# A change to a kernel

A Trainium2 kernel in raw Bass. Each change is traced through the code before it is run; then its result is given, and at the end why.

## The inputs

From the reference program:

~~~python
D_MODEL = 1024
BATCH = 1
SEQ = 512
DEPTH = 1
RMS_EPS = 1e-6
N_MOD = 6
POOL_WINDOWS = (2, 4, 8, 16)
POOL_WIDTH = D_MODEL // 2
POOL_GROUP = POOL_WIDTH // len(POOL_WINDOWS)
MLA_HEADS = 8
QK_NOPE = D_MODEL // 16
QK_ROPE = D_MODEL // 32
V_HEAD = D_MODEL // 16
Q_LORA = D_MODEL // 4
KV_LORA = D_MODEL // 8
ROPE_THETA = 10000.0
Q_BLOCK = 128
MLA_WIDTH = MLA_HEADS * V_HEAD
IN_WIDTH = POOL_WIDTH + Q_LORA + KV_LORA + QK_ROPE + 2 * D_MODEL
PEER_HEADS = 8
PEER_KEYS = 128
PEER_EXPERTS = PEER_KEYS * PEER_KEYS
PEER_QUERY = 256
PEER_TOPK = 16
PEER_CHUNK = 128
kernel_name = "hybrid_pool_mla_peer_block"
_drawn_inputs = setup_inputs
def setup_inputs(seed: int = 0) -> dict:
    key = jax.random.key(seed)
    ks = jax.random.split(key, 24)
    L, D = DEPTH, D_MODEL
    def nrm(k, shape, scale):
        return jax.random.normal(k, shape, jnp.float32) * scale
    def gain(k, shape):
        return 1.0 + nrm(k, shape, 0.01)
    return {
        "x": nrm(ks[0], (BATCH, SEQ, D), 1.0),
        "c": nrm(ks[1], (BATCH, D), 1.0),
        "w_ada": nrm(ks[2], (L, D, N_MOD * D), 0.5 * D ** -0.5),
        "b_ada": nrm(ks[3], (L, N_MOD * D), 0.01),
        "g_pre1": gain(ks[4], (L, D)),
        "g_post1": gain(ks[5], (L, D)),
        "w_in": nrm(ks[6], (L, D, IN_WIDTH), D ** -0.5),
        "w_pool_group": nrm(ks[7], (L, len(POOL_WINDOWS), POOL_GROUP, POOL_GROUP), POOL_GROUP ** -0.5),
        "pool_scale": 1.0 + nrm(ks[8], (L, POOL_WIDTH), 0.1),
        "w_pool_o": nrm(ks[9], (L, POOL_WIDTH, D), POOL_WIDTH ** -0.5),
        "g_q_lat": gain(ks[10], (L, Q_LORA)),
        "w_q_up": nrm(ks[11], (L, Q_LORA, MLA_HEADS * (QK_NOPE + QK_ROPE)), Q_LORA ** -0.5),
        "g_kv_lat": gain(ks[12], (L, KV_LORA)),
        "w_kv_up": nrm(ks[13], (L, KV_LORA, MLA_HEADS * (QK_NOPE + V_HEAD)), KV_LORA ** -0.5),
        "w_mla_o": nrm(ks[14], (L, MLA_WIDTH, D), MLA_WIDTH ** -0.5),
        "w_out": nrm(ks[15], (L, D, D), D ** -0.5),
        "g_pre2": gain(ks[16], (L, D)),
        "g_post2": gain(ks[17], (L, D)),
        "w_query": nrm(ks[18], (L, D, PEER_HEADS * PEER_QUERY), D ** -0.5),
        "sub_keys1": nrm(ks[19], (L, PEER_HEADS, PEER_KEYS, PEER_QUERY // 2), (PEER_QUERY // 2) ** -0.5),
        "sub_keys2": nrm(ks[20], (L, PEER_HEADS, PEER_KEYS, PEER_QUERY // 2), (PEER_QUERY // 2) ** -0.5),
        "expert_u": nrm(ks[21], (L, PEER_EXPERTS, D), D ** -0.5),
        "expert_v": nrm(ks[22], (L, PEER_EXPERTS, D), 0.1),
    }
def setup_inputs(seed=0):
    import zlib
    import numpy as np
    out = dict(_drawn_inputs(seed))
    spreads = {}
    factors = {'g_pre1': 3.284, 'g_post1': 3.279, 'g_q_lat': 8.0, 'g_kv_lat': 6.67, 'g_post2': 8.0}
    for name, (base, spread) in spreads.items():
        noise = np.random.default_rng([zlib.crc32(name.encode()), seed]).standard_normal(out[name].shape)
        drawn = base * np.exp(spread * noise) if base else spread * noise
        out[name] = __import__('jax').numpy.asarray(drawn.astype(out[name].dtype))
    for name, factor in factors.items():
        out[name] = (out[name] * factor).astype(out[name].dtype)
    return out
~~~

## The kernel

This version passes the check below. Parts that the changes do not touch are left out, as marked.

~~~python
from contextlib import ExitStack
import concourse.bass as bass
from concourse import mybir
F32 = mybir.dt.float32
F32R = mybir.dt.float32r
BF16 = mybir.dt.bfloat16
U32 = mybir.dt.uint32
ALU = mybir.AluOpType
ACT = mybir.ActivationFunctionType
AX_X = mybir.AxisListType.X
P = 128
SEQ, D = 512, 1024
NT, ND = SEQ // P, D // P
HALF = 512
# ... lines 15 to 17 left out
HEADS, NOPE, VH = 8, 64, 64
# ... lines 19 to 21 left out
RH, TOPK, KEYS = 8, 16, 128
SIDES = 2 * RH
NEG = -3.0e38
KH = 2
ADA_FIRST, ADA_ATT, ADA_MERGE = 4, 4, 4
W_IN = 0
W_MERGE = W_IN + 2 * KH
W_OUT = W_MERGE + 2 * 6
W_QUERY = W_OUT + 2 * KH
# ... lines 31 to 33 left out
STREAM += [("W", i) for i in range(W_IN + KH, W_MERGE)]
STREAM += [("A", KH * ADA_FIRST + i) for i in range(KH * ADA_ATT)]
STREAM += [("W", W_MERGE), ("W", W_MERGE + 1)]
for _t in range(KH * ADA_MERGE):
    STREAM += [("A", KH * (ADA_FIRST + ADA_ATT) + _t), ("W", W_MERGE + 2 + _t)]
STREAM += [("W", i) for i in range(W_MERGE + 2 + KH * ADA_MERGE, N_W)]
PLACE = {block: j for j, block in enumerate(STREAM)}
SHIFT1, SCALE1, GATE1, SHIFT2, SCALE2, GATE2 = range(6)
CHUNKS = [(SCALE1, 0), (SHIFT1, 0), (SCALE1, 1), (SHIFT1, 1)]
CHUNKS += [(vec, half) for vec in (GATE1, SHIFT2, SCALE2, GATE2) for half in range(2)]
PAIRS = KEYS // 2
QUADS = 4
TURNS = P // (4 * QUADS)
E_FIRST, E_BETWEEN, E_BESIDE, E_TAIL = 6, 4, TURNS // 2, 6
# ... lines 48 to 53 stand in the diff
def build(nc, x, c_col, b_ada, g_pre1, g_post1, g_pre2, g_post2, g_q, g_kv, wstream, w_q_up, w_kv_up,
          w_group, pool_scale, keys, pool_band, rope_cos, rope_sin, ident_in, mask_in, iota_in,
          expert_u, expert_v, out):
    g_scratch = nc.dram_tensor("g_scratch", (KEYS, KEYS, SEQ), F32, kind="Internal").ap()
    h_scratch = nc.dram_tensor("h_scratch", (P, NT * D), F32, kind="Internal").ap()
    act_scratch = nc.dram_tensor("act_scratch", (EARLY, P, 2 * SEQ), F32, kind="Internal").ap()
    base = (nc.sbuf_base + 31) // 32 * 32
    ctx = ExitStack()
    with ctx:
        def sem(name):
            return ctx.enter_context(nc.semaphore(name))
        def at(name, kb, shape, dt=F32):
            return nc.alloc_sbuf_tensor_at(name, shape, dt, offset=base + int(kb * 1024))
        bank = [ctx.enter_context(nc.psum_tensor(f"bank{i}", [P, HALF], F32)) for i in range(8)]
        h = at("h", 0, [P, NT, D])
        mod = at("mod", 16, [P, 6, D])
        ident = at("ident", 40, [P, P])
        iota = at("iota", 40.5, [P, P])
        stat = at("stat", 41, [P, 96])
        SS1, SSL, SSZ, SSH, SSY = 0, 8, 16, 24, 32
# ... lines 74 to 78 left out
        xh = at("xh", 42, [P, ND, SEQ], F32R)
        xl = at("xl", 58, [P, ND, SEQ], F32R)
        ring = at("ring", 74, [P, RING, 4, HALF])
        w2 = at("w2", 98, [P, 2, 2, 4, HALF], F32R)
# ... lines 83 to 98 left out
        xT = at("xT", 186.5, [P, ND, SEQ])
        squares = at("squares", 146.5, [P, 4, D])
        ypT = at("ypT", 146.5, [P, 2, POOL_G, SEQ], F32R)
        oT = at("oT", 162.5, [P, 2, 4, SEQ], F32R)
        wkvu = at("wkvu", 162.5, [P, HEADS * (NOPE + VH)])
        wqu = at("wqu", 166.5, [P, 2, HEADS * QK])
        latT = at("latT", 172.5, [P, 3, SEQ])
        xrow = at("xrow", 178.5, [P, 2, D])
        vv = at("vv", 178.5, [P, NT, HEADS, VH])
        osb = at("osb", 186.5, [P, HEADS, VH])
        mx = at("mx", 188.5, [P, 2, SEQ])
        qs = at("qs", 188.5, [P, 2, HEADS, QK])
        rtmp = at("rtmp", 194.5, [P, 2, HEADS, ROPE])
        pr = at("pr", 188.5, [P, 2, HALF])
        prT = at("prT", 192.5, [P, 2, 4, P])
        lat = at("lat", 196.5, [P, NT, LAT])
# ... lines 115 to 121 stand in the diff
        best_c = at("best_c", 146.5, [P, RH, TOPK], U32)
        best_ab = at("best_ab", 147, [P, 2, RH, TOPK], U32)
        best_abf = at("best_abf", 148, [P, 2, RH, TOPK])
# ... lines 125 to 127 left out
        picksT = at("picksT", 152, [P, 3, SEQ])
        top_v = at("top_v", 195, [P, NT, SIDES, TOPK])
        top_if = at("top_if", 199, [P, NT, SIDES, TOPK])
# ... lines 131 to 133 left out
        raw_u = at("raw_u", 0, [P, 2, 2, D])
        u_part = at("u_part", 171, [P, 2, 2, ND, P], F32R)
        gel = at("gel", 187, [P, 2, 2, SEQ])
        raw_v = at("raw_v", 74, [P, 2, 2, D])
        v_part = at("v_part", 90, [P, 2, 2, 2, D], F32R)
        w_part = at("w_part", 122, [P, 2, 2, 2, SEQ], F32R)
        yacc = at("yacc", 138, [P, NT, D])
# ... lines 141 to 143 left out
        squares3 = at("squares3", 74, [P, 4, D])
# ... lines 145 to 155 left out
        s_half = sem("half_used")
# ... lines 157 to 159 left out
        s_mod = sem("mod_chunk")
        s_whi2 = sem("weight_high")
        s_wlo2 = sem("weight_low")
        s_sq = sem("squares_summed")
        s_var = sem("variance")
        s_std = sem("std")
        s_r1 = sem("rstd1")
        s_xs = sem("x_scaled")
        s_x1tr = sem("x_rows_transposed")
        s_xraw = sem("xT_read")
# ... lines 170 to 175 stand in the diff
        s_xp = sem("xpool_psum")
        s_xps = sem("xpool_ready")
        s_lp = sem("lat_psum")
# ... lines 179 to 202 left out
        s_o = sem("att_o_rows")
        s_otr = sem("att_o_transposed")
        s_oTh = sem("oT_high")
        s_oT = sem("oT_ready")
# ... lines 207 to 213 left out
        s_z = sem("out_psum")
        s_zs = sem("out_rows")
        s_h1 = sem("h_updated")
# ... lines 217 to 219 left out
        s_scr = sem("scores_psum")
# ... lines 221 to 231 left out
        s_hin = sem("h_back")
        s_spill = [sem(f"early_gelu_stored{i}") for i in range(2)]
        s_al = [sem(f"early_gelu_back{i}") for i in range(2)]
        s_ul = [sem(f"u_loaded{i}") for i in range(2)]
        s_vl = [sem(f"v_loaded{i}") for i in range(2)]
        s_gl = [sem(f"g_loaded{i}") for i in range(2)]
        s_uhi = sem("u_high")
# ... lines 239 to 247 left out
        s_yd = sem("y_added")
# ... lines 249 to 252 left out
        freed = []
        def two(signal, value):
            halves = sum(1 for x in freed if x[0] is s_half)
            freed.extend([(s_half, halves + 1), (signal, value)])
        two(s_xp, NT)
        two(s_lp, NT)
        for c in range(2):
# ... lines 260 to 267 stand in the diff
        SCORE_BANK = (0, 1, 6)
        ADA_BANK = [4, 5, 6, 7] + [7] * ADA_ATT + [4, 5, 6, 7]
        ATT_ADA = 4 * KH + 2
        STEPS = UNITS + 6
        def read_prT(engine, copy, w):
            n = w // HEADS + 1
# ... lines 274 to 276 left out
            copy(prT[:, w % 2, 0:n, :], bank[2 + w % 2][:, 0:n * P].rearrange("p (k t) -> p k t", k=n)
# ... lines 278 to 280 left out
        def _(sp):
# ... lines 282 to 286 left out
            sp.dma_start(mod[0:1, 0:2, :], b_ada[0:2, :].unsqueeze(0)).then_inc(s_bias, 16)
            def early_tables():
                sp.dma_start(gcol[:], g_pre1).then_inc(s_gc, 16)
                sp.dma_start(ga[:, 0, :], g_pre2.to_broadcast([P, D])).then_inc(s_g1, 16)
                sp.dma_start(ga[:, 1, :], g_post1.to_broadcast([P, D])).then_inc(s_g1, 16)
# ... lines 292 to 299 left out
            for j, (kind, b) in enumerate(STREAM):
# ... lines 301 to 309 left out
                if (kind, b) == ("A", KH * ADA_FIRST + RING - 1):
                    sp.wait_ge(s_zero, 2)
                    sp.dma_start(mod[0:1, 2:6, :], b_ada[2:6, :].unsqueeze(0)).then_inc(s_bias, 16)
                if (kind, b) == ("W", W_MERGE + 2):
                    sp.wait_ge(s_mod, ADA_FIRST + 2)
                    sp.dma_start(ga[:, 1, :], g_post2.to_broadcast([P, D])).then_inc(s_g2, 16)
                if (kind, b) == ("W", W_QUERY + 1):
                    sp.wait_ge(s_mod, len(CHUNKS))
                    sp.dma_start(key_sb[:], keys).then_inc(s_key, 16)
            sp.wait_ge(s_h1, NT)
            sp.dma_start(h_scratch, h[:].rearrange("p i n -> p (i n)")).then_inc(s_hout, 16)
            sp.wait_ge(s_hout, 16)
            sp.wait_ge(s_xn, NT)
            def load_u(n, s):
                sp.dma_start(raw_u[:, s, :, :], expert_u[bass.ds(n, 1)].rearrange("o p e n -> (o p) e n")
                             ).then_inc(s_ul[s], 16)
            def early_pair(n, s):
# ... lines 327 to 329 left out
                sp.dma_start(act_scratch[bass.ds(n, 1)].rearrange("o p n -> (o p) n"),
                             gel[:, s, :, :].rearrange("p e n -> p (e n)")).then_inc(s_spill[s], 16)
# ... lines 332 to 367 left out
            with sp.Fori(0, FULL // 2 - 1) as it:
                for s in range(2):
                    sp.wait_ge(s_ulo, it * 4 + (2 * (EARLY + s) + 2))
# ... lines 371 to 379 left out
            sp.wait_ge(s_ulo, 2 * PAIRS)
            sp.wait_ge(s_hout, 16)
            sp.dma_start(h[:].rearrange("p i n -> p (i n)"), h_scratch).then_inc(s_hin, 16)
# ... lines 383 to 393 left out
        def _(pool):
            nc.gpsimd.memset(ones[:], 1.0)
            nc.gpsimd.memset(mod[:, 0:2, :], 0.0).then_inc(s_zero, 1)
            def low_weight(b):
                pool.wait_ge(s_whi2, b + 1)
                nc.gpsimd.tensor_tensor(w2[:, b % 2, 1, :, :], ring[:, PLACE["W", b] % RING, :, :],
                                        w2[:, b % 2, 0, :, :].bitcast(F32), ALU.subtract).then_inc(s_wlo2, 1)
            for b in range(N_W):
# ... lines 402 to 407 stand in the diff
                hi, lo = (u_part[:, e, r, :, :].rearrange("p k n -> p (k n)") for r in (0, 1))
                nc.gpsimd.tensor_tensor(lo, raw_u[:, s, e, :], hi.bitcast(F32), ALU.subtract).then_inc(s_ulo, 1)
            def low_v(j, s):
                for e in range(2):
                    pool.wait_ge(s_vhi, j * 2 + (e + 1))
                    nc.gpsimd.tensor_tensor(v_part[:, s, e, 1, :], raw_v[:, s, e, :],
                                            v_part[:, s, e, 0, :].bitcast(F32), ALU.subtract).then_inc(s_vlo, 1)
            with pool.Fori(0, EARLY // 2) as it:
# ... lines 416 to 431 stand in the diff
                    low_v(it * 2 + (FULL + s), s)
        @block.scalar
        def _(act):
# ... lines 435 to 437 left out
            def high_weight(b):
                j = PLACE["W", b]
                act.wait_ge(s_ring[j % RING], 16 * (j // RING + 1))
                if b >= 2:
                    act.wait_ge(*freed[b - 2])
                a.activation(w2[:, b % 2, 0, :, :], ring[:, j % RING, :, :], ACT.Copy).then_inc(s_whi2, 1)
            def high_x(i, n, b0=4):
                act.wait_ge(s_xtr, n)
                for b in range(2):
                    last = a.activation(xh[:, 4 * b:4 * b + 4, i * P:(i + 1) * P],
                                        bank[b0 + 2 * (i % 2) + b][:].rearrange("p (k t) -> p k t", k=4), ACT.Copy)
                last.then_inc(s_xT, 1)
# ... lines 450 to 452 left out
            last.then_inc(s_sq, 1)
            act.wait_ge(s_var, 1)
            a.activation(stat[:, SS1:SS1 + 4], stat[:, SS1:SS1 + 4], ACT.Sqrt).then_inc(s_std, 1)
# ... lines 456 to 466 left out
            def high_x1(d):
                act.wait_ge(s_xm, d + 1)
                a.activation(xh[:, d, :], xT[:, d, :], ACT.Copy).then_inc(s_x1h, 1)
# ... lines 470 to 486 left out
            for i in range(NT):
                act.wait_ge(s_xp, i + 1)
                a.activation(xpool[:, i, :], bank[i][:], ACT.Copy).then_inc(s_xps, 1)
            high_weight(3)
            for i in range(NT):
                act.wait_ge(s_lat, i + 1)
                a.activation(squares[:, i, 0:Q_LORA], lat[:, i, 0:Q_LORA], ACT.Square,
                             accum_out=stat[:, SSL + i:SSL + i + 1])
                last = a.activation(squares[:, i, Q_LORA:Q_LORA + KV_LORA], lat[:, i, Q_LORA:Q_LORA + KV_LORA],
                                    ACT.Square, accum_out=stat[:, SSL + NT + i:SSL + NT + i + 1])
            last.then_inc(s_sq, 1)
            act.wait_ge(s_var, 2)
            a.activation(stat[:, SSL:SSL + 2 * NT], stat[:, SSL:SSL + 2 * NT], ACT.Sqrt).then_inc(s_std, 1)
            for g in range(POOL_G):
                act.wait_ge(s_yp, g + 1)
                a.activation(ypT[:, 0, g, :], bank[2 + g % 2][:], ACT.Copy, scale=psc[:, g:g + 1]).then_inc(s_yph, 1)
            for i in range(NT):
                act.wait_ge(s_ltr, i + 1)
                a.activation(latT[:, :, i * P:(i + 1) * P],
                             bank[4 + i][:, 0:3 * P].rearrange("p (k t) -> p k t", k=3), ACT.Copy).then_inc(s_latT, 1)
# ... lines 507 to 527 left out
            for u in range(STEPS):
                if u < UNITS:
                    n = (u // HEADS + 1) * P
# ... lines 531 to 533 left out
                    a.activation(pr[:, u % 2, 0:n], bank[SCORE_BANK[u % 3]][:, 0:n], ACT.Exp,
                                 bias=nmax[:, u:u + 1], accum_out=rsum[:, u:u + 1]).then_inc(s_exp, 1)
                w = u - 2
                if 0 <= w < UNITS and w % 2 == 0:
                    read_prT(act, lambda o, i_: a.activation(o, i_, ACT.Copy), w)
# ... lines 539 to 545 stand in the diff
                    high_weight(W_MERGE)
            high_weight(W_MERGE + 1)
            b = W_MERGE + 2
            for c in range(2):
                for g in range(2):
                    high_weight(b)
# ... lines 552 to 556 left out
                    high_weight(b + 1)
                    b += 2
                high_weight(b)
                high_weight(b + 1)
# ... lines 561 to 593 stand in the diff
                        act.wait_ge(s_scr, 4 * (n - 1) + m + 1)
                    a.activation(qT[:, m, :], bank[m][:], ACT.Copy).then_inc(s_qT, 1)
# ... lines 596 to 606 stand in the diff
            def early_tile(n, s, e, loads, stored):
                if e == 0 and stored is not None:
                    act.wait_ge(s_spill[s], stored)
                gelu(n * 2 + e, s, e)
                high_u(n * 2 + (e + 2), 1 - s, e, loads)
            def early_pair(it16, n, s, n0):
                for e in range(2):
                    early_tile(n, s, e, it16 + 8 * n0 + (16 if s == 0 else 32), it16 + 8 * n0)
            def early_pairs(n0, count):
# ... lines 616 to 624 stand in the diff
            def picks_exp(i):
                act.wait_ge(s_bv, i + 1)
                a.activation(gexp[:, 1, :, :], gexp[:, 0, :, :], ACT.Exp).then_inc(s_ge, 1)
# ... lines 628 to 631 left out
            for i in range(NT):
# ... lines 633 to 636 left out
                with act.Fori(0, E_BESIDE // 2) as it:
                    for s in range(2):
                        for e in range(2):
# ... lines 640 to 642 left out
                            for q in range(QUADS):
                                act.wait_ge(s_gmm, it * (4 * QUADS) +
                                            (QUADS + (i * TURNS + turn) * QUADS + q + 1))
                                a.activation(gate_t[:, :, bass.ds(it * (16 * QUADS) + (turn * 4 * QUADS + 4 * q), 4)],
                                             bank[q][:].rearrange("p (t k) -> p k t", t=4),
                                             ACT.Copy).then_inc(s_gev, 1)
# ... lines 649 to 656 left out
            def high_v(j, s, loads):
                act.wait_ge(s_vl[s], loads)
                for e in range(2):
                    a.activation(v_part[:, s, e, 0, :], raw_v[:, s, e, :], ACT.Copy).then_inc(s_vhi, 1)
# ... lines 661 to 678 stand in the diff
                full_pair(it * 2 + 2, 0, it * 16 + (8 * EARLY + 32), it * 16 + 32, it * (2 * YJ) + 2 * YJ)
            full_pair(FULL - 1, 1, None, 8 * FULL + 16, YJ * (FULL - 1))
            with act.Fori(0, EARLY // 2 - 1) as it:
                for s in range(2):
# ... lines 683 to 685 left out
                    act.wait_ge(s_y, j * YJ)
                    high_v(j + 1, 1 - s, it * 16 + (8 * FULL + (16 if s == 0 else 32)))
            for e in range(2):
                high_w(PAIRS - 2, 0, e)
            act.wait_ge(s_y, YJ * (PAIRS - 2))
# ... lines 691 to 702 stand in the diff
            count = [0]
            def link(ins):
                count[0] += 1
                ins.then_inc(s_chain, 1)
                dve.wait_ge(s_chain, count[0])
            def rstd(col, n, width, stage, signal=None):
                dve.wait_ge(s_sq, stage)
                for k, w in enumerate(width):
                    last = v.tensor_scalar(stat[:, col + n * k:col + n * (k + 1)], stat[:, col + n * k:col + n * (k + 1)],
                                           1.0 / w, EPS, ALU.mult, ALU.add)
                last.then_inc(s_var, 1)
                dve.wait_ge(s_std, stage)
                m = n * len(width)
                last = v.reciprocal(stat[:, col:col + m], stat[:, col:col + m])
                if signal is None:
                    link(last)
                else:
                    last.then_inc(signal, 1)
            def scaled(o, rows, r, g):
                return v.scalar_tensor_tensor(o, rows, r, g, ALU.mult, ALU.mult)
# ... lines 723 to 725 left out
            def ada_piece(i, k):
                q, kh = divmod(i, KH)
# ... lines 728 to 746 left out
            def ada_column(q):
# ... lines 748 to 751 left out
                if vec == SCALE1:
                    v.scalar_tensor_tensor(mcol[:, 0, cols], p, 1.0, gcol[:, cols], ALU.add, ALU.mult
                                           ).then_inc(s_mod, 1)
                else:
                    v.tensor_copy(mcol[:, 1, cols], p).then_inc(s_mod, 1)
            def ada_back(q):
# ... lines 758 to 767 left out
                last.then_inc(s_mod, 1)
            def low_x(i, n, b0=4):
                dve.wait_ge(s_xT, n)
                for b in range(2):
                    k = slice(4 * b, 4 * b + 4)
                    last = v.tensor_tensor(xl[:, k, i * P:(i + 1) * P],
                                           bank[b0 + 2 * (i % 2) + b][:].rearrange("p (k t) -> p k t", k=4),
                                           xh[:, k, i * P:(i + 1) * P].bitcast(F32), ALU.subtract)
                last.then_inc(s_xl, 1)
# ... lines 777 to 779 left out
            for c in range(2):
# ... lines 781 to 786 left out
                dve.wait_ge(s_mod, 2 * c + 2)
                dve.wait_ge(s_xraw, NT)
                def low_x1(d):
                    dve.wait_ge(s_x1h, d + 1)
                    v.tensor_tensor(xl[:, d, :], xT[:, d, :], xh[:, d, :].bitcast(F32), ALU.subtract).then_inc(s_x1l, 1)
                for d in range(4 * c, 4 * c + 4):
                    v.tensor_scalar(xT[:, d, :], xT[:, d, :], mcol[:, 0, d:d + 1], mcol[:, 1, d:d + 1],
                                    ALU.mult, ALU.add).then_inc(s_xm, 1)
# ... lines 795 to 814 left out
            for i in range(NT):
                scaled(lat[:, i, 0:Q_LORA], lat[:, i, 0:Q_LORA], stat[:, SSL + i:SSL + i + 1], gq[:])
                scaled(lat[:, i, Q_LORA:Q_LORA + KV_LORA], lat[:, i, Q_LORA:Q_LORA + KV_LORA],
                       stat[:, SSL + NT + i:SSL + NT + i + 1], gkv[:]).then_inc(s_ln, 1)
# ... lines 819 to 829 left out
            def kv_rows(i):
# ... lines 831 to 844 left out
                rotate(qs[:, i % 2, :, NOPE:QK], i, HEADS).then_inc(s_rot, 1)
# ... lines 846 to 858 left out
            for u in range(STEPS):
                if u < 4 * KH * ADA_ATT:
                    ada_piece(KH * ADA_FIRST + u // 4, u % 4)
                if u >= ATT_ADA + 2 and (u - ATT_ADA - 2) % (4 * KH) == 0:
                    ada_back(ADA_FIRST + (u - ATT_ADA - 2) // (4 * KH))
                if u < UNITS:
                    i = u // HEADS
# ... lines 866 to 868 left out
                    link(v.tensor_tensor(diag, diag, mask[:], ALU.add))
# ... lines 870 to 874 left out
                if u >= HEADS + 2 and (u - HEADS - 2) % HEADS == 0:
                    i = (u - HEADS - 2) // HEADS
                    dve.wait_ge(s_exp, HEADS * (i + 1))
                    link(v.reciprocal(rinv[:, 8 * i:8 * i + 8], rsum[:, 8 * i:8 * i + 8]))
# ... lines 879 to 891 stand in the diff
                for _ in range(4 - c):
                    ada_block(a0)
                    a0 += 1
                for g, s in ((0, s_ya), (1, s_yb)):
                    for i in range(NT):
# ... lines 897 to 902 left out
                        else:
                            link(last)
                            dve.wait_ge(s_yad, NT * c + i + 1)
                            v.tensor_tensor(sg[:, c, i, :], sg[:, c, i, :], r, ALU.add).then_inc(s_mg, 1)
                    if c == 0 and g == 0:
                        ada_block(a0)
                        a0 += 1
            for i in range(NT):
                low_x(i, i + 1, 0)
# ... lines 912 to 930 stand in the diff
                    for k in range(n):
                        last = v.max(vals(k)[:, lo:hi], src(k))
                    link(last)
                    for k in range(n):
                        last = v.max_index(idx(k)[:, lo:hi], vals(k)[:, lo:hi], src(k))
                    link(last)
                    if part == 0:
                        for k in range(n):
                            last = v.match_replace(src(k), vals(k)[:, lo:hi], src(k), NEG)
                        link(last)
            for n in range(4):
                sides = [(m % 2) * RH + 2 * n + m // 2 for m in range(4)]
                for m in range(4):
                    dve.wait_ge(s_scr, 4 * n + m + 1)
# ... lines 945 to 953 left out
            dve.wait_ge(s_top, SIDES)
            def spread(t, dim):
                return t.unsqueeze(dim).to_broadcast([P, RH, TOPK, TOPK])
            for i in range(NT):
# ... lines 958 to 982 left out
                with dve.Fori(0, E_BESIDE // 2) as it:
                    for turn in range(4):
                        for q in range(QUADS):
                            dve.wait_ge(s_gmm, it * (4 * QUADS) + ((i * TURNS + turn) * QUADS + q + 1))
                            for t in range(4):
                                def col(r):
# ... lines 989 to 994 left out
            def weigh(j, s, act_rows, loads, early_loads=None, add=None):
                dve.wait_ge(s_gl[s], loads)
                if early_loads is not None:
                    dve.wait_ge(s_al[s], early_loads)
                for e in range(2):
                    if early_loads is None:
                        dve.wait_ge(s_gelu, j * 2 + (2 * EARLY + e + 1))
# ... lines 1002 to 1012 left out
            def adder(j):
                def add(r):
                    dve.wait_ge(s_y, j * YJ + (r + 1))
                    o = yacc[:, r // 2, (r % 2) * HALF:(r % 2 + 1) * HALF]
                    v.tensor_tensor(o, bank[r % YB][:], o, ALU.add).then_inc(s_yd, 1)
                return add
            dve.wait_ge(s_gmm, QUADS * (1 + NT * TURNS))
            link(v.memset(yacc[:], 0.0))
            v.sem_inc(s_yd, YB)
            weigh(0, 0, gel, 16)
            with dve.Fori(0, FULL // 2 - 1) as it:
                weigh(it * 2 + 1, 1, gel, it * 16 + 16, add=adder(it * 2))
                weigh(it * 2 + 2, 0, gel, it * 16 + 32, add=adder(it * 2 + 1))
            weigh(FULL - 1, 1, gel, 8 * FULL, add=adder(FULL - 2))
            with dve.Fori(0, EARLY // 2) as it:
# ... lines 1028 to 1040 stand in the diff
                return nc.tensor.matmul(o, l, r, start=bool(first), stop=bool(last))
            def split(b):
                pe.wait_ge(s_wlo2, b + 1)
            PASSES = ((0, 0), (0, 1), (1, 0))
            def ada_sum(q):
                pe.wait_ge(s_ada, KH * (q + 1))
                vec, half = CHUNKS[q]
                m = mod[:, vec, half * HALF:(half + 1) * HALF]
                matmul(bank[ADA_BANK[q]][:], ones[:], m, True, True).then_inc(s_adp, 1)
            def ada_sum_columns(q):
                pe.wait_ge(s_ada, KH * (q + 1))
                vec, half = CHUNKS[q]
                for k in range(4):
                    col = half * HALF + k * P
                    last = matmul(bank[ADA_BANK[q]][:, 4 * q + k:4 * q + k + 1], mod[:, vec, col:col + P],
# ... lines 1056 to 1067 left out
            def project(b0, banks, signal, n=HALF):
                for kh in range(KH):
                    split(b0 + kh)
                    for i in range(NT):
                        for k in range(4):
                            for r, (xp, wp) in enumerate(PASSES):
                                last = matmul(bank[banks + i][:, 0:n],
                                              (xl if xp else xh)[:, 4 * kh + k, i * P:(i + 1) * P],
                                              w2[:, (b0 + kh) % 2, wp, k, 0:n], kh + k + r == 0,
                                              kh and k == 3 and r == 2)
                        if kh:
                            last.then_inc(signal, 1)
                    if not kh:
                        last.then_inc(s_half, 1)
            pe.wait_ge(s_zero, 1)
            pe.wait_ge(s_xraw, NT)
            for kh in range(KH):
# ... lines 1085 to 1087 left out
                for k in range(4):
                    pe.wait_ge(s_x1l, 4 * kh + k + 1)
# ... lines 1090 to 1095 left out
                if not kh:
                    last.then_inc(s_half, 1)
# ... lines 1098 to 1164 left out
            for u in range(STEPS):
                if u >= ATT_ADA and (u - ATT_ADA) % (4 * KH) == 0:
                    q = ADA_FIRST + (u - ATT_ADA) // (4 * KH)
                    if q > ADA_FIRST:
                        pe.wait_ge(s_mod, q)
                    ada_sum(q)
                if u < UNITS:
                    i, hd = divmod(u, HEADS)
                    if u >= 3:
                        pe.wait_ge(s_exp, u - 2)
                    matmul(bank[SCORE_BANK[u % 3]][:, 0:(i + 1) * P], QT[:, hd, i * P:(i + 1) * P],
                           KT[:, hd, 0:(i + 1) * P], True, True).then_inc(s_sc, 1)
                w = u - 2
                if 0 <= w < UNITS:
# ... lines 1179 to 1181 left out
                    for k in range(w // HEADS + 1):
                        last = nc.tensor.transpose(bank[2 + w % 2][:, k * P:(k + 1) * P],
                                                   pr[:, w % 2, k * P:(k + 1) * P], ident[:])
                    last.then_inc(s_ptr, 1)
                w = u - 3
# ... lines 1187 to 1205 stand in the diff
                if c:
                    pe.wait_ge(s_yad, NT)
                project(W_MERGE + 6 * c, 0, s_gp)
                if c:
                    pe.wait_ge(s_mg, NT)
                else:
                    pe.wait_ge(s_oT, NT)
                    pe.wait_ge(s_mod, ADA_FIRST + ADA_ATT)
                project(W_MERGE + 6 * c + 2, 4, s_gp)
                for g, (src, signal) in enumerate(((ypT, s_ya), (oT, s_yb))):
                    b = W_MERGE + 6 * c + 4 + g
                    split(b)
                    for i in range(NT):
                        pe.wait_ge(s_sg, 2 * NT * c + NT * g + i + 1)
                        for k in range(4):
                            for r, (xp, wp) in enumerate(PASSES):
                                last = matmul(bank[4 * g + i][:], src[:, xp, k, i * P:(i + 1) * P],
                                              w2[:, b % 2, wp, k, :], k + r == 0, k == 3 and r == 2)
# ... lines 1224 to 1228 left out
                if i == 0:
                    pe.wait_ge(s_yad, 2 * NT)
                transpose_rows(lambda k: sg[:, k // 4, i, (k % 4) * P:(k % 4 + 1) * P], 2 * (i % 2)).then_inc(s_xtr, 1)
# ... lines 1232 to 1241 stand in the diff
                    pe.wait_ge(s_xl, NT + i - 1)
                transpose_rows(row_blocks(zz[:, i, :]), 4 + 2 * (i % 2)).then_inc(s_xtr, 1)
            pe.wait_ge(s_xl, 2 * NT)
            def score(n):
                for m in range(4):
# ... lines 1247 to 1250 left out
                    for i in range(NT):
                        last = matmul(bank[4 + m][:, i * P:(i + 1) * P], qT[:, m, i * P:(i + 1) * P],
                                      key_sb[:, side, :], True, True)
                    last.then_inc(s_scr, 1)
            for n in range(4):
                for kh in range(KH):
# ... lines 1257 to 1268 left out
                    if not kh:
                        last.then_inc(s_half, 1)
# ... lines 1271 to 1285 left out
            pe.wait_ge(s_scs, SIDES)
# ... lines 1287 to 1311 left out
            def combine(j, s):
                pe.wait_ge(s_wlo, j * 2 + 2)
                pe.wait_ge(s_vlo, j * 2 + 2)
                for r in range(YJ):
                    pe.wait_ge(s_yd, j * YJ + (r + 1))
                    b = bank[r % YB]
                    tok = slice((r // 2) * P, (r // 2 + 1) * P)
                    col = slice((r % 2) * HALF, (r % 2 + 1) * HALF)
# ... lines 1320 to 1339 left out
def kernel(**inputs):
# ... lines 1341 to 1345 left out
    def blocks(w, n_chunks=None):
        rows, cols = w.shape
        b = w.reshape(rows // HALF, 4, P, cols // HALF, HALF).transpose(3, 0, 2, 1, 4)
        return b.reshape(cols // HALF, rows // HALF, P, 4 * HALF)
    def stream():
        ada = blocks(a["w_ada"][0])
        w_in = a["w_in"][0]
        pool_w = blocks(w_in[:, 0:HALF])
        lat_w = np.zeros((D, HALF), w_in.dtype)
        lat_w[:, 0:LAT] = w_in[:, HALF:HALF + LAT]
        gates = blocks(w_in[:, HALF + LAT:])
        pool_o, mla_o = blocks(a["w_pool_o"][0]), blocks(a["w_mla_o"][0])
        modulation = np.concatenate([ada[2 * vec + half] for vec, half in CHUNKS])
# ... lines 1359 to 1365 stand in the diff
        band = np.zeros((P, 3, POOL_G, P), f)
        for g, w in enumerate((2, 4, 8, 16)):
            for t in range(P):
# ... lines 1369 to 1375 left out
        ang = np.arange(SEQ, dtype=f)[:, None] * inv[None, :].astype(f)
# ... lines 1377 to 1403 left out
    for name, v in ins:
        v = np.ascontiguousarray(v)
        arrays[f"in_{name}"] = v
        args.append(nc.dram_tensor(f"in_{name}", v.shape, mybir.dt.from_np(v.dtype), kind="ExternalInput").ap())
    args.append(nc.dram_tensor("out_0", (SEQ, D), F32, kind="ExternalOutput").ap())
# ... lines 1409 to 1411 left out
~~~

## The check

Each version is built for the chip and then run in the instruction-level simulator with its race detector on. The run must end, and the outputs must be finite and agree with the reference within bounds. A version can fail by a data race, a semaphore race, a deadlock, NaN or inf, wrong values, a read of memory that it has not written, or a refusal by the build. The simulator fills memory that was never written with NaN and refuses most reads of bytes that still belong to an earlier tile.

## Change 1, to the kernel above

~~~diff
--- before.py
+++ after.py
@@ -48,6 +48,8 @@
 GOUT = 8
 EARLY = E_FIRST + (NT - 1) * E_BETWEEN + NT * E_BESIDE + E_TAIL
 FULL = PAIRS - EARLY
+OUT_ORDER = [(0, 0), (1, 0), (0, 1), (2, 0), (1, 1), (3, 0), (2, 1), (3, 1)]
+OUT_DONE = [max(OUT_ORDER.index((i, c)) for c in range(2)) + 1 for i in range(NT)]
 UNITS = NT * HEADS
 YJ = NT * 2
 YB = 4
@@ -115,7 +117,7 @@
         sg = at("sg", 178.5, [P, 3, NT, HALF])
         zz = at("zz", 146.5, [P, NT, D])
         squares2 = at("squares2", 162.5, [P, 4, D])
-        qT = at("qT", 170, [P, 4, SEQ])
+        qT = at("qT", 16, [P, 4, SEQ])
         scores = at("scores", 138, [P, NT, SIDES, KEYS])
         cand = at("cand", 138, [P, RH, TOPK, TOPK])
         best_v = at("best_v", 146, [P, RH, TOPK])
@@ -170,6 +172,7 @@
         s_xm = sem("xT_modulated")
         s_x1h = sem("x1_high")
         s_x1l = sem("x1_low")
+        s_x2 = sem("h_scaled")
         s_xn = sem("x_normed")
         s_xtr = sem("x_transposed")
         s_xT = sem("xT_ready")
@@ -260,8 +263,9 @@
             two(s_gp, NT * (2 * c + 1))
             two(s_gp, NT * (2 * c + 2))
             freed += [(s_ya, NT * (c + 1)), (s_yb, NT * (c + 1))]
-        for c in range(2):
-            two(s_z, NT * (c + 1))
+        for _ in range(2):
+            freed.append((s_half, sum(1 for x in freed if x[0] is s_half) + 1))
+        freed += [(s_z, OUT_ORDER.index((NT - 1, c)) + 1) for c in range(2)]
         for n in range(4):
             two(s_q, 4 * (n + 1))
         assert len(freed) == N_W
@@ -402,6 +406,10 @@
                 if b == W_MERGE:
                     pool.wait_ge(s_ktr, NT)
                     nc.gpsimd.memset(mod[:, 2:6, :], 0.0).then_inc(s_zero, 1)
+                if b == W_QUERY:
+                    for i in range(NT - 1):
+                        pool.wait_ge(s_x2, i + 1)
+                        nc.gpsimd.tensor_tensor(zz[:, i, :], zz[:, i, :], mod[:, SHIFT2, :], ALU.add).then_inc(s_xn, 1)
                 low_weight(b)
             def low_u(k, s, e):
                 pool.wait_ge(s_uhi, k + 1)
@@ -416,16 +424,16 @@
                 for s in range(2):
                     for e in range(2):
                         low_u(it * 4 + (2 * s + e), s, e)
-            for e in range(2):
-                low_u(2 * EARLY + e, 0, e)
+            def low_pair(p, s):
+                for e in range(2):
+                    low_u(p * 2 + (2 * EARLY + e), s, e)
+            low_pair(0, 0)
+            low_pair(1, 1)
             low_v(0, 0)
             with pool.Fori(0, FULL // 2 - 1) as it:
                 for s in range(2):
-                    for e in range(2):
-                        low_u(it * 4 + (2 * EARLY + 2 * s + 2 + e), 1 - s, e)
                     low_v(it * 2 + (s + 1), 1 - s)
-            for e in range(2):
-                low_u(2 * PAIRS - 2 + e, 1, e)
+                    low_pair(it * 2 + (s + 2), s)
             low_v(FULL - 1, 1)
             with pool.Fori(0, EARLY // 2) as it:
                 for s in range(2):
@@ -539,7 +547,7 @@
                 if u >= HEADS + 3 and (u - HEADS - 3) % HEADS == 0:
                     i = (u - HEADS - 3) // HEADS
                     act.wait_ge(s_otr, i + 1)
-                    a.activation(oT[:, 0, :, i * P:(i + 1) * P], bank[5][:].rearrange("p (k t) -> p k t", k=4),
+                    a.activation(oT[:, 0, :, i * P:(i + 1) * P], bank[4 + i % 2][:].rearrange("p (k t) -> p k t", k=4),
                                  ACT.Copy).then_inc(s_oTh, 1)
                 if u == UNITS + 1:
                     act.wait_ge(s_sc, UNITS)
@@ -561,33 +569,51 @@
                 b += 2
             for i in range(NT):
                 high_x(i, i + 1, 0)
-            for c in range(2):
+            for _ in range(4):
                 high_weight(b)
-                for i in range(NT):
-                    act.wait_ge(s_z, NT * c + i + 1)
-                    a.activation(zz[:, i, c * HALF:(c + 1) * HALF], bank[4 * c + i][:], ACT.Copy).then_inc(s_zs, 1)
-                if c == 0:
-                    high_weight(b + 1)
-                    b += 2
-            act.wait_ge(s_zs, 2 * NT)
-            for i in range(NT):
-                last = a.activation(squares2[:, i, :], zz[:, i, :], ACT.Square, accum_out=stat[:, SSZ + i:SSZ + i + 1])
-            last.then_inc(s_sq, 1)
-            act.wait_ge(s_var, 3)
-            a.activation(stat[:, SSZ:SSZ + 4], stat[:, SSZ:SSZ + 4], ACT.Sqrt).then_inc(s_std, 1)
+                b += 1
+            stage = [2]
+            def root(col):
+                stage[0] += 1
+                act.wait_ge(s_var, stage[0])
+                a.activation(stat[:, col:col + 1], stat[:, col:col + 1], ACT.Sqrt).then_inc(s_std, 1)
+            def out_rows(i):
+                act.wait_ge(s_z, OUT_DONE[i])
+                for c in range(2):
+                    last = a.activation(zz[:, i, c * HALF:(c + 1) * HALF], bank[4 * c + i][:], ACT.Copy)
+                last.then_inc(s_zs, 1)
+                act.wait_ge(s_zs, i + 1)
+                a.activation(squares2[:, i, :], zz[:, i, :], ACT.Square,
+                             accum_out=stat[:, SSZ + i:SSZ + i + 1]).then_inc(s_sq, 1)
+                root(SSZ + i)
+            def new_rows(i):
+                act.wait_ge(s_h1, i + 1)
+                a.activation(squares2[:, i, :], h[:, i, :], ACT.Square,
+                             accum_out=stat[:, SSH + i:SSH + i + 1]).then_inc(s_sq, 1)
+                root(SSH + i)
+            out_rows(0)
+            out_rows(1)
+            new_rows(0)
+            out_rows(2)
+            new_rows(1)
+            out_rows(3)
+            high_weight(b)
+            new_rows(2)
+            new_rows(3)
+            for i in range(NT):
+                high_x(i, NT + i + 1)
             high_weight(b + 1)
             b += 2
-            for i in range(NT):
-                act.wait_ge(s_h1, i + 1)
-                last = a.activation(squares2[:, i, :], h[:, i, :], ACT.Square, accum_out=stat[:, SSH + i:SSH + i + 1])
-            last.then_inc(s_sq, 1)
-            act.wait_ge(s_var, 4)
-            a.activation(stat[:, SSH:SSH + 4], stat[:, SSH:SSH + 4], ACT.Sqrt).then_inc(s_std, 1)
-            for i in range(NT):
-                high_x(i, NT + i + 1)
+            def high_u(k, s, e, loads):
+                act.wait_ge(s_ul[s], loads)
+                a.activation(u_part[:, e, 0, :, :].rearrange("p k n -> p (k n)"), raw_u[:, s, e, :],
+                             ACT.Copy).then_inc(s_uhi, 1)
             for n in range(4):
                 if b < N_W:
                     high_weight(b)
+                if n == 3:
+                    for e in range(2):
+                        high_u(e, 0, e, 16)
                 for m in range(4):
                     act.wait_ge(s_q, 4 * n + m + 1)
                     if n:
@@ -596,11 +622,6 @@
                 if b < N_W:
                     high_weight(b + 1)
                 b += 2
-            act.wait_ge(s_scr, SIDES)
-            def high_u(k, s, e, loads):
-                act.wait_ge(s_ul[s], loads)
-                a.activation(u_part[:, e, 0, :, :].rearrange("p k n -> p (k n)"), raw_u[:, s, e, :],
-                             ACT.Copy).then_inc(s_uhi, 1)
             def gelu(k, s, e):
                 act.wait_ge(s_act, k + 1)
                 a.activation(gel[:, s, e, :], bank[4 + e][:], ACT.Gelu_apprx_tanh).then_inc(s_gelu, 1)
@@ -616,9 +637,6 @@
                 with act.Fori(0, count // 2) as it:
                     for s in range(2):
                         early_pair(it * 16, it * 2 + (n0 + s), s, n0)
-            act.wait_ge(s_xn, NT)
-            for e in range(2):
-                high_u(e, 0, e, 16)
             for n in range(2):
                 for e in range(2):
                     early_tile(n, n, e, 16 if n == 0 else 32, None)
@@ -661,18 +679,19 @@
             def high_w(j, s, e):
                 act.wait_ge(s_w, j * 2 + (e + 1))
                 a.activation(w_part[:, s, e, 0, :], w_full[:, e, :], ACT.Copy).then_inc(s_whi, 1)
-            act.wait_ge(s_spill[0], 8 * EARLY)
-            act.wait_ge(s_spill[1], 8 * EARLY)
-            high_v(0, 0, 16)
             def full_pair(j, s, loads_u, loads_v, passed):
                 for e in range(2):
                     gelu(j * 2 + (2 * EARLY + e), s, e)
                     if loads_u is not None:
                         high_u(j * 2 + (2 * EARLY + e + 2), 1 - s, e, loads_u)
                     high_w(j, s, e)
-                if passed is not None:
+                if passed is None:
+                    high_v(0, 0, 16)
+                else:
                     act.wait_ge(s_y, passed)
                 high_v(j + 1, 1 - s, loads_v)
+            act.wait_ge(s_spill[0], 8 * EARLY)
+            act.wait_ge(s_spill[1], 8 * EARLY)
             full_pair(0, 0, 8 * EARLY + 16, 16, None)
             with act.Fori(0, FULL // 2 - 1) as it:
                 full_pair(it * 2 + 1, 1, it * 16 + (8 * EARLY + 32), it * 16 + 32, it * (2 * YJ) + YJ)
@@ -691,12 +710,11 @@
             high_v(PAIRS - 1, 1, 8 * PAIRS)
             for e in range(2):
                 high_w(PAIRS - 1, 1, e)
-            act.wait_ge(s_yd, YB + YJ * PAIRS)
-            for i in range(NT):
-                last = a.activation(squares3[:, i, :], yacc[:, i, :], ACT.Square, accum_out=stat[:, SSY + i:SSY + i + 1])
-            last.then_inc(s_sq, 1)
-            act.wait_ge(s_var, 5)
-            a.activation(stat[:, SSY:SSY + 4], stat[:, SSY:SSY + 4], ACT.Sqrt).then_inc(s_std, 1)
+            for i in range(NT):
+                act.wait_ge(s_yd, YB + YJ * (PAIRS - 1) + 2 * (i + 1))
+                a.activation(squares3[:, i, :], yacc[:, i, :], ACT.Square,
+                             accum_out=stat[:, SSY + i:SSY + i + 1]).then_inc(s_sq, 1)
+                root(SSY + i)
         @block.vector
         def _(dve):
             v = nc.vector
@@ -879,13 +897,13 @@
                     dve.wait_ge(s_pv, HEADS * (i + 1))
                     if i:
                         dve.wait_ge(s_otr, i)
-                    v.tensor_tensor(osb[:], bank[4][:].rearrange("p (h n) -> p h n", h=HEADS),
+                    v.tensor_tensor(osb[:], bank[4 + i % 2][:].rearrange("p (h n) -> p h n", h=HEADS),
                                     rinv[:, 8 * i:8 * i + 8].unsqueeze(2).to_broadcast([P, HEADS, VH]),
                                     ALU.mult).then_inc(s_o, 1)
                 if u >= HEADS + 3 and (u - HEADS - 3) % HEADS == 0:
                     i = (u - HEADS - 3) // HEADS
                     dve.wait_ge(s_oTh, i + 1)
-                    v.tensor_tensor(oT[:, 1, :, i * P:(i + 1) * P], bank[5][:].rearrange("p (k t) -> p k t", k=4),
+                    v.tensor_tensor(oT[:, 1, :, i * P:(i + 1) * P], bank[4 + i % 2][:].rearrange("p (k t) -> p k t", k=4),
                                     oT[:, 0, :, i * P:(i + 1) * P].bitcast(F32), ALU.subtract).then_inc(s_oT, 1)
             a0 = KH * (ADA_FIRST + ADA_ATT)
             for c in range(2):
@@ -912,19 +930,31 @@
             dve.wait_ge(s_g2, 16)
             for q in range(ADA_FIRST + ADA_ATT, len(CHUNKS)):
                 ada_back(q)
-            rstd(SSZ, NT, [D], 3)
             dve.wait_ge(s_mod, len(CHUNKS))
-            for i in range(NT):
+            stage = [2]
+            def rstd_row(col):
+                stage[0] += 1
+                rstd(col, 1, [D], stage[0])
+            def residual(i):
+                rstd_row(SSZ + i)
                 link(scaled(zz[:, i, :], zz[:, i, :], stat[:, SSZ + i:SSZ + i + 1], mod[:, GATE1, :]))
                 v.tensor_tensor(h[:, i, :], h[:, i, :], zz[:, i, :], ALU.add).then_inc(s_h1, 1)
-            dve.wait_ge(s_h1, NT)
-            rstd(SSH, NT, [D], 4)
-            for i in range(NT):
-                link(scaled(zz[:, i, :], h[:, i, :], stat[:, SSH + i:SSH + i + 1], mod[:, SCALE2, :]))
-                v.tensor_tensor(zz[:, i, :], zz[:, i, :], mod[:, SHIFT2, :], ALU.add).then_inc(s_xn, 1)
-                if i >= 1:
-                    low_x(i - 1, NT + i)
-            low_x(NT - 1, 2 * NT)
+            def norm2(i):
+                rstd_row(SSH + i)
+                scaled(zz[:, i, :], h[:, i, :], stat[:, SSH + i:SSH + i + 1], mod[:, SCALE2, :]).then_inc(s_x2, 1)
+            residual(0)
+            residual(1)
+            norm2(0)
+            residual(2)
+            norm2(1)
+            residual(3)
+            norm2(2)
+            norm2(3)
+            dve.wait_ge(s_x2, NT)
+            dve.wait_ge(s_xn, NT - 1)
+            v.tensor_tensor(zz[:, 3, :], zz[:, 3, :], mod[:, SHIFT2, :], ALU.add).then_inc(s_xn, 1)
+            for i in range(NT):
+                low_x(i, NT + i + 1)
             def top16(vals, idx, src, n):
                 for part in range(2):
                     lo, hi = 8 * part, 8 * part + 8
@@ -1028,13 +1058,17 @@
                 for s in range(2):
                     weigh(it * 2 + (FULL + s), s, act_in, it * 16 + (8 * FULL + 16), it * 16 + 16,
                           adder(it * 2 + (FULL + s - 1)))
-            for r in range(YJ):
-                adder(PAIRS - 1)(r)
-            rstd(SSY, NT, [D], 5)
-            dve.wait_ge(s_hin, 16)
-            for i in range(NT):
+            def finish(i):
+                rstd_row(SSY + i)
                 link(scaled(yacc[:, i, :], yacc[:, i, :], stat[:, SSY + i:SSY + i + 1], mod[:, GATE2, :]))
                 v.tensor_tensor(h[:, i, :], h[:, i, :], yacc[:, i, :], ALU.add).then_inc(s_fin, 1)
+            dve.wait_ge(s_hin, 16)
+            for i in range(NT):
+                for r in range(2 * i, 2 * i + 2):
+                    adder(PAIRS - 1)(r)
+                if i:
+                    finish(i - 1)
+            finish(NT - 1)
         @block.tensor
         def _(pe):
             def matmul(o, l, r, first, last):
@@ -1187,19 +1221,17 @@
                 if 0 <= w < UNITS:
                     i, hd = divmod(w, HEADS)
                     pe.wait_ge(s_prT[w % 2], w // 2 + 1)
-                    if hd == 0 and i:
-                        pe.wait_ge(s_o, i)
+                    if hd == 0 and i >= 2:
+                        pe.wait_ge(s_oT, i - 1)
                     for k in range(i + 1):
-                        last = matmul(bank[4][:, hd * VH:(hd + 1) * VH], prT[:, w % 2, k, :], vv[:, k, hd, :],
+                        last = matmul(bank[4 + i % 2][:, hd * VH:(hd + 1) * VH], prT[:, w % 2, k, :], vv[:, k, hd, :],
                                       k == 0, k == i)
                     last.then_inc(s_pv, 1)
                 if u >= HEADS + 3 and (u - HEADS - 3) % HEADS == 0:
                     i = (u - HEADS - 3) // HEADS
                     pe.wait_ge(s_o, i + 1)
-                    if i:
-                        pe.wait_ge(s_oT, i)
                     for k in range(4):
-                        last = nc.tensor.transpose(bank[5][:, k * P:(k + 1) * P],
+                        last = nc.tensor.transpose(bank[4 + i % 2][:, k * P:(k + 1) * P],
                                                    osb[:, 2 * k:2 * k + 2, :].rearrange("p h n -> p (h n)"), ident[:])
                     last.then_inc(s_otr, 1)
             for c in range(2):
@@ -1232,10 +1264,24 @@
             for q in range(ADA_FIRST + ADA_ATT, len(CHUNKS)):
                 ada_sum(q)
             pe.wait_ge(s_xl, NT)
-            project(W_OUT, 0, s_z)
-            pe.wait_ge(s_mod, len(CHUNKS))
-            project(W_OUT + KH, 4, s_z)
-            pe.wait_ge(s_zs, 2 * NT)
+            def out_piece(i, c, kh):
+                for k in range(4):
+                    for r, (xp, wp) in enumerate(PASSES):
+                        last = matmul(bank[4 * c + i][:], (xl if xp else xh)[:, 4 * kh + k, i * P:(i + 1) * P],
+                                      w2[:, c, wp, k, :], kh + k + r == 0, kh and k == 3 and r == 2)
+                return last
+            for c in range(2):
+                split(W_OUT + c)
+                if c:
+                    pe.wait_ge(s_mod, len(CHUNKS))
+                for i in range(NT):
+                    last = out_piece(i, c, 0)
+                last.then_inc(s_half, 1)
+            for i, c in OUT_ORDER:
+                if i == 0:
+                    split(W_OUT + 2 + c)
+                out_piece(i, c, 1).then_inc(s_z, 1)
+            pe.wait_ge(s_zs, NT)
             for i in range(NT):
                 pe.wait_ge(s_xn, i + 1)
                 if i >= 2:
@@ -1359,7 +1405,7 @@
         parts = [pool_w[0], blocks(lat_w)[0]]
         for c in range(2):
             parts += [gates[c], gates[2 + c], pool_o[c], mla_o[c]]
-        parts += list(blocks(a["w_out"][0])) + list(blocks(a["w_query"][0]))
+        parts += list(blocks(a["w_out"][0]).transpose(1, 0, 2, 3)) + list(blocks(a["w_query"][0]))
         weights = np.concatenate(parts)
         return np.stack([(modulation if kind == "A" else weights)[i] for kind, i in STREAM])
     def tables():
~~~

### Trace

1. Hunks in order.
   - `OUT_ORDER` and `OUT_DONE` are added.
   - `qT` moves from 170 to 16 KiB; `s_x2` is added.
   - `freed` for the w_out blocks uses `s_half` twice, then `s_z`.
   - Pool: SHIFT2 is added for rows 0..2, and `low_pair` is reordered against `low_v`.
   - ACT: attention reads `bank[4 + i % 2]`; the output norms go per row; `high_u(0..1)` moves into n == 3; `high_v(0)` moves into `full_pair`; the final squares go per row.
   - DVE: the matching banks, `residual`/`norm2`, `finish`.
   - PE: PV and transposes share `bank[4 + i % 2]`; `out_piece` runs in two kh phases.
   - Host: w_out blocks are transposed to kh-major.

2. w_out layout. `blocks` gives [column half, row half, P, 2048]; `.transpose(1, 0, 2, 3)` gives kh first. So W_OUT+c is (kh 0, c) and W_OUT+2+c is (kh 1, c). W_MERGE = 4 and W_OUT = 16, which is even, so both blocks for c sit in slot c, as `w2[:, c, wp, k, :]` reads. Each list element is still [2, P, 2048], so the concatenation keeps its shape.

3. Slot release. `freed[16]` and `freed[17]` are the next two `s_half` values; PE increments once after each c of the kh 0 phase. `freed[18]` is `s_z` 6, since (3,0) has index 5; `freed[19]` is 8. Blocks 20 and 21 wait for those, and all c pieces are then done. Later `two(s_q, ...)` counts from the list itself, so the half counts agree.

4. Eight accumulation groups are open at once. Is any bank shared? `bank[4 * c + i]` gives eight distinct banks. Start is only at kh = k = r = 0, so no group clears another's bits, which the Trainium skill's PSUM page warns of. Banks 0..3 are released by `s_xl` NT, banks 4..7 by `s_mod` 12.

5. Row pipeline counts. `OUT_DONE` = 3, 5, 7, 8. ACT order is out0, out1, new0, out2, new1, out3, new2, new3, giving stages 3..10. DVE order is residual0, residual1, norm0, residual2, norm1, residual3, norm2, norm3, also 3..10. Each `root` waits on the `s_var` that its partner raised, and each `rstd` on the matching `s_std`. `s_zs` now ends at 4, which PE's `pe.wait_ge(s_zs, NT)` matches.

6. Is the removed `dve.wait_ge(s_h1, NT)` still needed? `norm2(i)` reads `h[:, i]` that DVE wrote. It waits on the `s_sq` of `new_rows(i)`, which waited `s_h1` i+1, so the read is ordered. The same chain lets `norm2` overwrite `zz[:, i]` after the residual add read it. `squares2[:, i]` is written twice by ACT, with the first write complete through `s_sq` and `s_var`.

7. `s_xn` has two incrementers. Can a wait be met by different ones? Pool raises 1..3; DVE waits `s_xn` 3 before raising 4, so the order is fixed. Row 3 is read back on DVE only after `s_x2` NT. SHIFT2 is complete, because DVE waited `s_mod` 12 before the first norm. Pool waits inside b == W_QUERY until norm2(2); that needs out rows and blocks up to W_OUT+3, whose lows precede it. ACT's `high_weight(W_QUERY)` before `new_rows(2)` needs only `s_z` 6. No cycle.

8. Transposes and `low_x`. PE's third transpose waits `s_xl` NT+1, raised by `low_x(0, NT + 1)`, which DVE reaches without PE's third transpose. ACT's `high_x` runs after `new_rows(3)`. Rows 0 and 1 flow first, so this closes.

9. `qT` at 16: 4·512·4 = 8 KiB, so 16..24, which is `mod[:, 0:2]` (SHIFT1, SCALE1). Those chunks go into `mcol` early; GATE1 through GATE2 start at 24. `raw_u` ends at 16. No printed late access touches `mod[:, 0:2]`.

10. `high_u` before scoring ends. `u_part` is 171..187. `scores` is 4·16·128·4 = 32 KiB, 138..170, clear of it. The old `qT`, 170..178, would have clashed; it has moved. `squares2` reaches 178.5 but is ACT's own finished write; `sg` was last read by transposes before `s_z`. Could `key_sb` lie there? Its address is left out. `raw_u` lies over `h`; its load is announced by `s_ul[0]`. The printed order has SP wait for the h store and `s_xn` NT first, and the fourth `s_xn` follows every `norm2` read. SP's stream needs lows only to W_QUERY+4; ACT has issued W_QUERY+7 before n == 3, so no cycle.

11. Attention banks. Row i+1 writes the bank opposite to row i's. At u = 11, PV row 1 head 0 goes to bank 5, then the transposes of row 0 go to bank 4 after `s_o` 1. Row 2 reuses bank 4 after `s_oT` 1, and row 3 bank 5 after `s_oT` 2. That wait follows ACT's `s_oTh` and DVE's subtract. Bank 5's first write is at u = 11, as before, and now without the `s_o` wait ahead of it. Were earlier readers ordered? PV w = 8 waits `s_prT[0]` 5 from ACT's even `read_prT`, and w = 7 waited on the odd `s_prT`, whose copy the visible lines give to the other reader, seemingly DVE; that call is left out. Both queues are strict FIFO by the Trainium skill's TensorE page. Bank 7 alone serves the modulation sums. The last transposes are at u = 35, below STEPS = 38.

12. Full phase. EARLY = 6 + 12 + 16 + 6 = 40, FULL = 24. Pool order is u0, u1, v0, then v1, u2, v2, u3, ..., u23, v23. In the last trip, it = 10: v21, u22, v22, u23, so counts are complete. ACT `full_pair(0)`: gelu of pair 0, `high_u` of pair 1, `high_w(0)`, then `high_v(0)` and `high_v(1)`. Does `high_w(0)` need v? It waits `s_w` from `weigh(0)`, whose printed waits are loads and gelu. Pool's u1 precedes v0, matching ACT. A middle pair j issues `high_u(j+1)` before waiting `s_y` 8j, so u(j+1) never needs combine(j). PE's loop is left out; act(j+1) then combine(j) fits.

13. Tail. `s_yd` starts at YB; row i is final at YB + 8·63 + 2(i+1), which ACT waits for. `squares3` covers `raw_v`; combine(63) waited for all `s_vlo`, so its readers are done. `finish` stages are 11..14 on both sides. `dve.wait_ge(s_hin, 16)` moves ahead of the adders; the h load needs `s_ulo` 2·PAIRS, long met.

14. No fault was found in the printed lines. The riskiest new access is `high_u` into `u_part` while scoring runs; it is closed by `qT` at 16 and `scores` ending at 170, leaving only unseen addresses. Next is bank reuse in attention, closed by `pe.wait_ge(s_oT, i - 1)`. The forecast is a pass.

Verdict before the run: it passes the check (chance of passing: 83 in 100).

### Result

The version deadlocked.

~~~text
DeadlockException: Deadlock detected!
simulate(): machine quiescent with 32 timeline(s) still parked — deadlock:
  core 0 I-1106: parked on SemWait { wait: SyncWait { sync_type: semaphore, id: 130, ant_name: Some("h_scaled"), wait_mode: sem_ge_imm, wait_value: Some(3), wait_reg: None }, receive_overhead_ns: 35 }
  core 0 I-11946: parked on SemWait { wait: SyncWait { sync_type: semaphore, id: 131, ant_name: Some("x_normed"), wait_mode: sem_ge_imm, wait_value: Some(3), wait_reg: None }, receive_overhead_ns: 12 }
  core 0 I-1662: parked on SemWait { wait: SyncWait { sync_type: semaphore, id: 113, ant_name: Some("half_used"), wait_mode: sem_ge_imm, wait_value: Some(9), wait_reg: None }, receive_overhead_ns: 8 }
[cut]
~~~

## Trying a fix

The three printed waits, with the rest cut, form a cycle. `h_scaled` 3 is Pool's wait for row 2. `x_normed` 3 is PE's before its third transpose; DVE's wait for that count comes after `norm2(3)`. `half_used` 9 is ACT's.

ACT starts at W_MERGE + 2 = 6 and issues six blocks per c, so b is 18 before `for _ in range(4):`, not 16. The loop takes 18..21, and `high_weight(b)` before `new_rows(2)` is block 22. `freed[20]` is `s_half` 9, after eight earlier halves. PE raises it in the first query projection, behind all transposes, which need `norm2(2)` and hence `new_rows(2)`. Step 7 took this block for W_QUERY.

The loop must issue only 18 and 19. Shortening it also restores 21 after `high_x` and 22..27 in the n loop.

~~~diff
--- before.py
+++ after.py
@@ -570,5 +570,5 @@
             for i in range(NT):
                 high_x(i, i + 1, 0)
-            for _ in range(4):
+            for _ in range(2):
                 high_weight(b)
                 b += 1
~~~

Block 20 now waits `s_z` 6 and block 21 `s_z` 8, both raised without any norm row. Blocks 22..27 follow in n = 0..2, so every block is issued once and SP can finish its stream before `high_u` at n == 3. Space and semaphore totals do not change. The risk is a fault that the deadlock hid: `u_part` or `qT` over an unseen tensor, or the reordered full phase. These weigh moderately. Chance of passing: 77 in 100.

The patched version passed the check.

The pass confirms that the four-turn lead was the fault, and with it gone the reordered full phase and the `qT` and `u_part` placements met no complaint, though no hunk was tested alone; the patched version was not run on a chip. The patch cures the cycle and adds no wait. It gives up no part of the change, and the printed lines show no other place to mend. One word of the try is wrong: the patch does not restore block 21 to a place after `high_x`, since the old code issued it before those calls; it only restores 22..27 to the n loop.

## Why change 1 failed

The rule comes from the code: a queue's later work cannot satisfy its own earlier wait. `high_weight(b)` waits on `freed[b - 2]`, so its place among the norm rows is safe only while that entry is raised by work that needs none of the rows that ACT does after it.

Before the change the old loop issued 18 to 20, block 21 came between the two norms, and block 22 came only in the query loop, after every `high_x`. The Trainium skill's hang page lists unsatisfiable waits as a cause of hangs, so a chip would hang too (not run).

The trace in hindsight. Step 7 went wrong: "ACT's `high_weight(W_QUERY)` before `new_rows(2)` needs only `s_z` 6". It never carried `b` by hand from the printed `b = W_MERGE + 2`. Its claim that `norm2(2)` needs only out rows and blocks up to W_OUT+3, its "No cycle", and the forecast in step 14 fall with it: ACT reaches `new_rows(2)` only after block 22's wait. The old code gives a second check: a removed `b += 2` and the kept one advance `b` by four before the query loop, and 18 + 4 leaves exactly 22 to 27 for `if b < N_W`.

Step 3 derived `freed[18]` and `freed[19]` but stopped before `freed[20]`, the entry that decides. Step 5 listed the ACT rows without the `high_weight(b)` between them.

Step 8's "Rows 0 and 1 flow first, so this closes" fails in this version: `low_x(0, NT + 1)` comes after `norm2(3)` on DVE, which is never reached. Step 10's "so no cycle" fails with it, since ACT never reaches n == 3. Both orders close in the patched version.

To carry over. When prefetch calls with a running index are moved among dependent stages, carry the index in from its last printed assignment. For each call, check that its slot's release does not need work later on the same queue.
